# A change to a kernel

A Trainium2 kernel in raw Bass. Each change is traced through the code before it is run; then its result is given, and at the end why.

## The inputs

From the reference program:

~~~python
D_MODEL = 2048
BATCH = 1
SEQ = 256
DEPTH = 2
DEC_BATCH = 8
DEC_SEQ = 8
PAST_LEN = 2048
PAGE_SIZE = 128
N_MIXERS = 2
N_DELTA_LAYERS = (DEPTH + 1) // N_MIXERS
N_POOL_LAYERS = DEPTH // N_MIXERS
EXPAND = 2
D_INNER = EXPAND * D_MODEL
HEAD_DIM = 128
N_QK_HEADS = D_MODEL // HEAD_DIM
N_V_HEADS = D_INNER // HEAD_DIM
QK_DIM = N_QK_HEADS * HEAD_DIM
CONV_WIDTH = 4
CONV_DIM = 2 * QK_DIM + D_INNER
DELTA_IN_DIM = CONV_DIM + D_INNER + 2 * N_V_HEADS
CHUNK = 64
POOL_WINDOWS = (2, 4, 8, 16)
N_POOL_GROUPS = len(POOL_WINDOWS)
POOL_GROUP_DIM = D_INNER // N_POOL_GROUPS
POOL_BUF = max(POOL_WINDOWS) - 1
NORM_EPS = 1e-6
kernel_name = 'hybrid_gated_delta_pool_decoder_step'
_drawn_inputs = setup_inputs
def setup_inputs(seed: int = 0) -> dict:
    key = jax.random.key(seed)
    ks = jax.random.split(key, 20)
    f32 = jnp.float32
    nd, npl = N_DELTA_LAYERS, N_POOL_LAYERS
    dt = jnp.exp(jax.random.uniform(ks[7], (nd, N_V_HEADS), f32, np.log(1e-3), np.log(1e-1)))
    return {
        'x_prompt': jax.random.normal(ks[0], (BATCH, SEQ, D_MODEL), f32),
        'x_sample': jax.random.normal(ks[1], (DEC_BATCH, DEC_SEQ, D_MODEL), f32),
        'state_delta': 0.1 * jax.random.normal(ks[2], (nd, DEC_BATCH, N_V_HEADS, HEAD_DIM, HEAD_DIM), f32),
        'cache_conv': jax.random.normal(ks[3], (nd, DEC_BATCH, CONV_WIDTH - 1, CONV_DIM), f32),
        'cache_pool': jax.random.normal(ks[4], (npl, DEC_BATCH, POOL_BUF, D_INNER), f32),
        'norm_w': 1.0 + 0.02 * jax.random.normal(ks[5], (DEPTH, D_MODEL), f32),
        'final_norm_w': 1.0 + 0.02 * jax.random.normal(ks[6], (D_MODEL,), f32),
        'delta_w_in': jax.random.normal(ks[8], (nd, D_MODEL, DELTA_IN_DIM), f32) * D_MODEL ** -0.5,
        'delta_conv_w': jax.random.normal(ks[9], (nd, CONV_WIDTH, CONV_DIM), f32) * CONV_WIDTH ** -0.5,
        'delta_a_log': jnp.log(jax.random.uniform(ks[10], (nd, N_V_HEADS), f32, 1.0, 16.0)),
        'delta_dt_bias': dt + jnp.log(-jnp.expm1(-dt)),
        'delta_o_norm_w': 1.0 + 0.02 * jax.random.normal(ks[11], (nd, HEAD_DIM), f32),
        'delta_w_out': jax.random.normal(ks[12], (nd, D_INNER, D_MODEL), f32) * D_INNER ** -0.5,
        'pool_w_in': jax.random.normal(ks[13], (npl, D_MODEL, 2 * D_INNER), f32) * D_MODEL ** -0.5,
        'pool_w_group': jax.random.normal(ks[14], (npl, N_POOL_GROUPS, POOL_GROUP_DIM, POOL_GROUP_DIM), f32) * POOL_GROUP_DIM ** -0.5,
        'pool_scale': 1.0 + 0.02 * jax.random.normal(ks[15], (npl, D_INNER), f32),
        'pool_w_out': jax.random.normal(ks[16], (npl, D_INNER, D_MODEL), f32) * D_INNER ** -0.5,
    }
def setup_inputs(seed=0):
    import zlib
    import numpy as np
    out = dict(_drawn_inputs(seed))
    spreads = {}
    factors = {'final_norm_w': 2.789, 'delta_o_norm_w': 4.822, 'pool_scale': 6.801}
    for name, (base, spread) in spreads.items():
        noise = np.random.default_rng([zlib.crc32(name.encode()), seed]).standard_normal(out[name].shape)
        drawn = base * np.exp(spread * noise) if base else spread * noise
        out[name] = __import__('jax').numpy.asarray(drawn.astype(out[name].dtype))
    for name, factor in factors.items():
        out[name] = (out[name] * factor).astype(out[name].dtype)
    return out
~~~

## The kernel

This version passes the check below. Parts that the changes do not touch are left out, as marked.

~~~python
import concourse.bass as bass
from concourse import mybir
P = 128
NPT, NSEQ, SLEN = 256, 8, 8
T = NPT + NSEQ * SLEN
DM, DI = 2048, 4096
KT = DM // P
NH = DM // P
QKV = 2 * DM + DI
TAPS = 4
SW = SLEN + TAPS - 1
S_AT = NPT + TAPS - 1
CW = S_AT + NSEQ * SW
CV = CW - (TAPS - 1)
# ... lines 15 to 20 left out
EPS = 1e-6
# ... lines 22 to 24 left out
PK = 4
LEAD = 2
# ... lines 27 to 29 left out
HEADS = 4
# ... lines 31 to 36 left out
GC, NBETA, HBETA, NBE, EGC, DEC = (5 * k for k in range(6))
EGL = 30
def build(nc, x_prompt, x_sample, state_delta, cache_conv, cache_pool, norm_w, final_norm_w, delta_w_in,
          delta_conv_w, delta_a_log, delta_dt_bias, delta_o_norm_w, delta_w_out, pool_w_in, pool_w_group,
          pool_scale, pool_w_out, y_prompt, y_sample, new_sd_p, new_cc_p, new_cp_p, new_sd_s, new_cc_s, new_cp_s):
    def place(at, name, shape, dt=F32):
        size = 1 if dt == U8 else 4
        for n in shape:
            size *= n
        t = nc.alloc_sbuf_tensor_at(name, [P] + list(shape), dt, offset=at[0])
        at[0] += (size + 31) // 32 * 32
        return t
# ... lines 49 to 55 left out
    ident = place(m, "ident", [P])
    ones = place(m, "ones", [P])
    mask_p = place(m, "mask_p", [P])
    mask_s = place(m, "mask_s", [P])
# ... lines 60 to 63 left out
    convw = place(m, "convw", [NH, 4, TAPS])
    table = place(m, "table", [NH, 50])
    small = place(m, "small", [64])
    shared = m[0]
    a = [shared]
    convin = place(a, "convin", [4, CW])
    zraw = place(a, "zraw", [2, T])
    cc_in = place(a, "cc_in", [4, P])
# ... lines 72 to 78 stand in the diff
    k_t = place(a, "k_t", [3, P])
    qk_r = place(a, "qk_r", [3, P])
    vb = place(a, "vb", [5, P])
    dec = place(a, "dec", [5, P])
# ... lines 83 to 89 left out
    s_s = place(a, "s_s", [NSEQ, 2, P])
    s_p = place(a, "s_p", [2, P])
# ... lines 92 to 94 left out
    kq_in = place(a, "kq_in", [2, NSEQ * SLEN])
    ksqs = place(a, "ksqs", [2, P])
# ... lines 97 to 102 stand in the diff
    sq = place(g, "sq", [4, T])
# ... lines 104 to 141 left out
    ps = nc.alloc_psum_tensor("ps", [P, 8, 512], F32)
    D0, D1, D2, D3 = (ps[:, n, :] for n in (4, 5, 6, 7))
    ht_dram = nc.dram_tensor("ht_save", (P, KT * T), F32, kind="Internal").ap()
    gc_dram = nc.dram_tensor("gc_rows", (NH * 5, P), F32, kind="Internal").ap()
    sems = {}
    def E(name):
        if name not in sems:
            sems[name] = nc.alloc_semaphore(name)
        return sems[name]
    w_in = delta_w_in[0].rearrange("(k p) c -> p k c", p=P)
# ... lines 152 to 155 left out
    def rounds(eng, n):
        for e in ENG:
            eng.wait_ge(E(f"{e}_round"), n)
# ... lines 159 to 171 left out
    def load(sp, n, slot, halves):
        if not (isinstance(n, int) and n < 4):
            sp.wait_ge(E("w_hi"), n - 3)
            sp.wait_ge(E("w_lo"), n - 3)
        for dst, src in halves:
            sp.dma_start(dst, src).then_inc(E(f"w_landed{slot}"), 16)
    def one_block(slot, w3, k0, c1):
        dst = wraw[:, slot, :].rearrange("p (k c) -> p k c", k=PK)
        return ((dst[:, 0:2, :], w3[:, k0:k0 + 2, bass.ds(c1, 256)]),
                (dst[:, 2:4, :], w3[:, k0 + 2:k0 + 4, bass.ds(c1, 256)]))
    def split_hi(act, n, slot, width=1024):
# ... lines 183 to 185 left out
        nc.scalar.activation(whi[:, slot, 0:width], wraw[:, slot, 0:width], ACT.Copy).then_inc(E("w_hi"), 1)
    def split_lo(dve, n, slot, width=1024):
        dve.wait_ge(E("w_hi"), n + 1)
        nc.vector.tensor_tensor(wlo[:, slot, 0:width], wraw[:, slot, 0:width], whi[:, slot, 0:width].bitcast(F32),
                                ALU.subtract).then_inc(E("w_lo"), 1)
    def k_tile(slot, k_w, hi, lo, k_x, pair, first, last):
        mm = nc.tensor.matmul
        for h in range(2):
            w = slice(256 * k_w + P * h, 256 * k_w + P * h + P)
            o = ps[:, 2 * pair + h, 0:T]
            mm(o, whi[:, slot, w], hi[:, k_x, :], start=first, stop=False)
# ... lines 197 to 203 stand in the diff
            def two_blocks(slot, k0, c1, c2):
                dst = wraw[:, slot, :].rearrange("p (k c) -> p k c", k=PK)
                return ((dst[:, :, 0:P], w_in[:, k0:k0 + PK, bass.ds(c1, P)]),
                        (dst[:, :, P:2 * P], w_in[:, k0:k0 + PK, bass.ds(c2, P)]))
# ... lines 208 to 217 left out
            sp.dma_start(gvec[:, 0, :], delta_a_log[0].partition_broadcast(P)).then_inc(E("gvec_in"), 16)
            sp.dma_start(gvec[:, 1, :], delta_dt_bias[0].partition_broadcast(P)).then_inc(E("gvec_in"), 16)
# ... lines 220 to 223 left out
            def cache_rows(i):
                cc = cache_conv[0].rearrange("b r c -> (b r) c")
# ... lines 226 to 249 stand in the diff
            for t in (ident, mask_p, tri_p, blk_s):
                gp.memset(t[:], 0.0 if t in (ident, mask_p) else 1.0).then_inc(E("consts"), 1)
            gp.memset(ones[:], 1.0).then_inc(E("consts"), 1)
# ... lines 253 to 260 left out
            keep_where(ident[:], ident[:], 0, [[-1, P]], 1, 1.0, ALU.not_equal).then_inc(E("ident"), 1)
# ... lines 262 to 294 left out
            def delta(n):
                rounds(pool, n)
                pool.wait_ge(E("ident"), 1)
                for u in range(5):
                    last = gp.tensor_tensor(xm[:, u, :], ident[:], ones[:], ALU.mult)
                last.then_inc(E("x_init"), 1)
                pool.wait_ge(E("sum_sb"), n)
                gp.tensor_tensor(small[:, 8:14], small[:, 0:6], minushalf[:, 0:6], ALU.pow).then_inc(E("rnorm"), 1)
                pool.wait_ge(E("rnorm"), n)
                pool.wait_ge(E("cur"), n)
                gp.tensor_tensor(small[:, 16:20].rearrange("p (v c) -> p v c", v=2),
                                 small[:, 8:10].rearrange("p (o c) -> p o c", o=1).to_broadcast([P, 2, 2]),
                                 cur[:, EGC:EGC + 4].rearrange("p (v c) -> p v c", v=2), ALU.mult)
                gp.tensor_tensor(small[:, 20:21], small[:, 10:11], cur[:, EGC + 4:EGC + 5], ALU.mult).then_inc(E("rqe"), 1)
                pool.wait_ge(E("dec"), n)
                pool.wait_ge(E("qk_r"), n)
                for v in range(2):
                    gp.tensor_tensor(amat[:, 2 * v:2 * v + 2, :], qk_r[:, 0:2, :], dec[:, 2 * v:2 * v + 2, :], ALU.mult)
                gp.tensor_tensor(amat[:, 4, :], qk_r[:, 2, :], dec[:, 4, :], ALU.mult).then_inc(E("a_mat"), 1)
                pool.wait_ge(E("k_tok"), n)
                gp.tensor_tensor(k_m[:], k_tok[:, 2:3, :].to_broadcast([P, NSEQ, P]), wide(seqmask[:], NSEQ), ALU.mult
                                 ).then_inc(E("k_m"), 1)
                pool.wait_ge(E("ksqs_ps"), n)
                sv = s_s[:].rearrange("p b v c -> p (b v) c")
                gp.tensor_tensor(sv, sv, wide(cur[:, EGL + 4:EGL + 20], 16), ALU.mult).then_inc(E("s_scaled"), 1)
                pool.wait_ge(E("osum_sb"), n)
                gp.tensor_tensor(small[:, 32:37], small[:, 24:29], minushalf[:, 0:5], ALU.pow).then_inc(E("ro"), 1)
                pool.wait_ge(E("ro"), n)
                gp.tensor_tensor(small[:, 40:41], ones[:, 0:1], ones[:, 0:1], ALU.mult).then_inc(E("pool_round"), 1)
# ... lines 324 to 327 left out
        def _(act):
# ... lines 329 to 368 left out
            def loop_of(i):
                return not isinstance(i, int)
            def qk_evac(i, used):
# ... lines 372 to 377 left out
            def v_evac(i, used):
                act.wait_ge(E("w_used"), used)
                if loop_of(i):
                    act.wait_ge(E("conv"), i * 16)
                sc.activation(convin[:, 2:4, TAPS - 1:S_AT], ps[:, 2:4, 0:NPT], ACT.Copy)
                sc.activation(conv_strips(convin, 2, 4, TAPS - 1, SLEN), toks(ps[:, 2:4, NPT:T]), ACT.Copy
                              ).then_inc(E("v_evac"), 1)
            def z_evac(i, used):
                act.wait_ge(E("w_used"), used)
                if loop_of(i):
                    act.wait_ge(E("gate"), i)
                sc.activation(zraw[:], ps[:, 0:2, 0:T], ACT.Copy).then_inc(E("z_evac"), 1)
            def cc_evac(i):
                if loop_of(i):
# ... lines 392 to 398 stand in the diff
                    act.wait_ge(E("cc_o"), i)
                act.wait_ge(E("qk_evac"), i + 1)
                act.wait_ge(E("v_evac"), i + 1)
                sc.activation(tail[:, :, 0:24].rearrange("p n (b r) -> p n b r", b=NSEQ),
                              conv_strips(convin, 0, 4, SLEN, TAPS - 1), ACT.Copy)
                sc.activation(tail[:, :, 24:27], convin[:, :, NPT:NPT + 3], ACT.Copy).then_inc(E("tail"), 1)
            def cc_store(i):
                if loop_of(i):
# ... lines 407 to 454 stand in the diff
                act.wait_ge(E("kn_ps"), n)
                sc.activation(k_t[:], blocks(D3[:, 0:384], 3), ACT.Copy)
                sc.activation(kq_in[:, 0, :], D3[:, 256:320], ACT.Copy)
                sc.activation(kq_in[:, 1, :], samp[:, 0, 0:64], ACT.Copy).then_inc(E("k_t"), 1)
# ... lines 459 to 462 left out
                sc.activation(a_t[:, 0:4, :], blocks(D2, 4), ACT.Copy)
                sc.activation(a_t[:, 4, :], D3[:, 0:P], ACT.Copy).then_inc(E("a_t"), 1)
# ... lines 465 to 472 stand in the diff
                    copy_units(ym, "y", k < S_LEVELS)
# ... lines 474 to 482 stand in the diff
                sc.activation(u_m[:, 0:2, :], blocks(D2[:, 0:256], 2), ACT.Copy).then_inc(E("u1"), 1)
                split(10)
                act.wait_ge(E("o_all"), n)
# ... lines 486 to 499 stand in the diff
            act.wait_ge(E("x_lo"), KT)
            act.wait_ge(E("ht_saved"), 16)
            act.wait_ge(E("conv_zero"), 1)
# ... lines 503 to 509 left out
            for j in range(10, 12 + LEAD):
# ... lines 511 to 530 stand in the diff
            for k in range(1, KT, 2):
# ... lines 532 to 618 left out
            v.tensor_scalar(blocks(gct[:], NH), table[:, :, GC:GC + 5], -1.0, None, ALU.mult).then_inc(E("gct"), 1)
            dve.wait_ge(E("g_pe"), 3)
            v.tensor_copy(gcr[0:80, :], D1[0:80, 0:P]).then_inc(E("gcr"), 1)
# ... lines 622 to 669 stand in the diff
                for u in range(5):
                    last = v.scalar_tensor_tensor(lmat[:, u, :], D0[:, P * (u % 2 if u < 4 else 2):P * (u % 2 if u < 4 else 2) + P],
                                                  cur[:, NBETA + u:NBETA + u + 1], dec[:, u, :], ALU.mult, ALU.mult)
                last.then_inc(E("l_mat"), 1)
                dve.wait_ge(E("qk_ps"), n)
                v.tensor_tensor(qk_r[:], blocks(D1[:, 0:384], 3), wide(small[:, 8:11], 3), ALU.mult).then_inc(E("qk_r"), 1)
                dve.wait_ge(E("c_all"), 1)
                dve.wait_ge(E("x_init"), n)
                dve.wait_ge(E("l_mat"), n)
                v.copy_predicated(xm[:], level[:, 0:1, :].to_broadcast([P, 5, P]), lmat[:]).then_inc(E("x"), 1)
                for k in range(1, LEVELS):
# ... lines 681 to 684 left out
                    last = v.copy_predicated(xm[:, 0:4, :], level[:, k:k + 1, :].to_broadcast([P, 4, P]), blocks(D2, 4))
# ... lines 686 to 691 stand in the diff
                        v.scalar_tensor_tensor(vb[:, 4, :], D3[:, 256:384], cur[:, NBE + 4:NBE + 5], vb[:, 4, :], ALU.mult, ALU.add
# ... lines 693 to 698 stand in the diff
                    r = slice(64 * q, 64 * q + 64)
                    last = v.tensor_scalar(ud_s[r, q, :], u_m[r, 2, :], cur[r, DEC + 4:DEC + 5], None, ALU.mult)
                last.then_inc(E("ud_s"), 1)
                dve.wait_ge(E("au0_ps"), n)
# ... lines 703 to 708 stand in the diff
                    u = 2 * q + 1
                    last = v.scalar_tensor_tensor(vb[:, u, :], D1[:, P * q:P * q + P], cur[:, NBE + u:NBE + u + 1], vb[:, u, :],
                                                  ALU.mult, ALU.add)
                last.then_inc(E("r1"), 1)
                for q in range(2):
# ... lines 714 to 719 stand in the diff
                dve.wait_ge(E("au1_ps"), n)
                dve.wait_ge(E("o1"), n)
                v.tensor_tensor(o_m[:, 1:4:2, :], blocks(D0[:, 0:256], 2), o_m[:, 1:4:2, :], ALU.add).then_inc(E("o_all"), 1)
                dve.wait_ge(E("s1_ps"), n)
                for q in range(2):
# ... lines 725 to 730 stand in the diff
                dve.wait_ge(E("s_scaled"), n)
                for q in range(4):
# ... lines 733 to 738 stand in the diff
                dve.wait_ge(E("ot_ps"), n)
                b = branch[:, bass.ds(d * 2, 2), :]
                v.scalar_tensor_tensor(b[:, :, 0:NPT], blocks(D0, 2), vecs[:, V_O:V_O + 1], gate[:, :, 0:NPT], ALU.mult, ALU.mult)
                v.scalar_tensor_tensor(b[:, :, NPT:T], blocks(D1[:, 0:P], 2), vecs[:, V_O:V_O + 1], gate[:, :, NPT:T],
                                       ALU.mult, ALU.mult).then_inc(E("dve_round"), 1)
# ... lines 744 to 753 stand in the diff
            tr = nc.tensor.transpose
            def one(out, lhsT, rhs):
                return mm(out, lhsT, rhs, start=True, stop=True)
            pe.wait_ge(E("ident"), 1)
            pe.wait_ge(E("x_in"), 48)
            for k in range(KT):
# ... lines 760 to 764 left out
                tr(b[:, 2 * P:T], xtok[0:64, 2, P * k:P * k + P], ident[0:64, 0:64]).then_inc(E("tiles_t"), 1)
# ... lines 766 to 795 left out
            def project(i, at, count):
                for p in range(at, at + count):
                    job, k = p // KT, p % KT
                    n = i * 12 + (HEADS + p // PK)
                    if k == 0 and not isinstance(i, int):
                        pe.wait_ge(E(("z_evac", "v_evac", "qk_evac")[job]), i if job < 2 else i + 1)
                    if k == 0 and isinstance(i, int) and job == 2:
                        pe.wait_ge(E("qk_evac"), 1)
                    if k % PK == 0:
                        pe.wait_ge(E("w_lo"), n + 1)
                    last = k_tile((p // PK) % 4, k % PK, xhi, xlo, k, job % 2, k == 0, k == KT - 1)
                    if k % PK == PK - 1:
# ... lines 808 to 814 stand in the diff
                pe.wait_ge(E("ident"), 1)
# ... lines 816 to 820 left out
            one(D1[:, 0:64], shift[:], gtail[:]).then_inc(E("g_pe"), 1)
# ... lines 822 to 827 left out
            one(D3[:, 0:256], ones[0:64, :], gsb[0:64, :, :].rearrange("p b h -> p (b h)")).then_inc(E("g_pe"), 1)
            project(0, 16, 8)
            pe.wait_ge(E("gct"), 1)
            tr(D1[0:80, 0:P], gct[:], ident[:]).then_inc(E("g_pe"), 1)
# ... lines 832 to 835 left out
            pe.wait_ge(E("cc_evac"), 1)
            cache_out(0)
            project(0, 40, 8)
# ... lines 839 to 852 stand in the diff
                tr(D1[:, 3 * P:4 * P], samp[:, 2, :], ident[:])
# ... lines 854 to 859 stand in the diff
                    last = tr(D3[:, P * u:P * u + P], k_tok[:, u, :], ident[:])
# ... lines 861 to 863 left out
                pe.wait_ge(E("sum_sb"), n)
# ... lines 865 to 886 left out
                pe.wait_ge(E("a_mat"), n)
                turned(D2, D3, amat, "at_ps", True)
                for k in range(1, LEVELS):
# ... lines 890 to 894 left out
                    if k == 1:
# ... lines 896 to 903 stand in the diff
                        pe.wait_ge(E("state_landed"), n * 32)
# ... lines 905 to 910 left out
                    if k == 3:
                        pe.wait_ge(E("ksqs"), n)
# ... lines 913 to 922 stand in the diff
                for q, u in enumerate((0, 2, 4)):
                    last = one(D1[:, P * q:P * q + P], ym[:, u, :], vb[:, u, :])
# ... lines 925 to 931 left out
                one(D0[:, 0:256], k_tok[:, 0, :], ud[:].rearrange("p v c -> p (v c)")).then_inc(E("s0_ps"), 1)
                fill(1)
                pe.wait_ge(E("s0"), n)
# ... lines 935 to 940 stand in the diff
                for q, u in enumerate((1, 3)):
                    last = one(D2[:, P * q:P * q + P], ym[:, u, :], vb[:, u, :])
# ... lines 943 to 949 left out
                pe.wait_ge(E("o1"), n)
# ... lines 951 to 961 stand in the diff
                fill(1)
# ... lines 963 to 968 stand in the diff
                def fill(count):
                    count = 48 - at[0] if count is None else count
# ... lines 971 to 973 left out
            with pe.Fori(1, NH) as i:
                fill = beside(i)
                def cached_landed(i=i):
                    pe.wait_ge(E("cc_landed"), i * 48 + 48)
                def cached_in(i=i):
                    cache_in(i)
# ... lines 980 to 990 stand in the diff
        for k in range(tiles):
            act.wait_ge(E("xnorm"), KT * r + k + 1)
            nc.scalar.activation(xhi[:, k, :], xn[:, k % 4, :], ACT.Copy).then_inc(E("x_hi"), 1)
    def norm_scale(dve, r):
        dve.wait_ge(E("ssum"), 10 * r)
        nc.vector.tensor_scalar(rb2[:], D0[:, 0:T], 1.0 / DM, EPS, ALU.mult, ALU.add).then_inc(E("ms"), 1)
# ... lines 997 to 1154 left out
    with nc.Block() as block:
# ... lines 1156 to 1188 left out
        def _(act):
# ... lines 1190 to 1192 left out
            for gi in range(NG):
                base, g4 = POOL + 40 * gi, 4 * gi
                def split(t, q):
                    split_hi(act, t * 8 + (base + LEAD + q), (LEAD + q) % 4)
# ... lines 1197 to 1231 left out
        def _(dve):
# ... lines 1233 to 1235 left out
            for gi, win in enumerate(WINDOWS):
                base, g4 = POOL + 40 * gi, 4 * gi
                adds = gi + 1
                def split(t, q):
                    split_lo(dve, t * 8 + (base + LEAD + q), (LEAD + q) % 4)
# ... lines 1241 to 1357 left out
~~~

## The check

Each version is built for the chip and then run in the instruction-level simulator with its race detector on. The run must end, and the outputs must be finite and agree with the reference within bounds. A version can fail by a data race, a semaphore race, a deadlock, NaN or inf, wrong values, a read of memory that it has not written, or a refusal by the build. The simulator fills memory that was never written with NaN and refuses most reads of bytes that still belong to an earlier tile.

## Change 1, to the kernel above

~~~diff
--- before.py
+++ after.py
@@ -72,7 +72,7 @@
     cc_out = place(a, "cc_out", [4, P])
     tail = place(a, "tail", [4, 27])
     silu = place(a, "silu", [4, CV])
-    th = place(a, "th", [4, CV])
+    convout = place(a, "convout", [4, CV])
     gate = place(a, "gate", [2, T])
     samp = place(a, "samp", [3, P])
     k_tok = place(a, "k_tok", [3, P])
@@ -97,6 +97,7 @@
     o_m = amat
     cur = place(a, "cur", [50])
     cwcur = place(a, "cwcur", [4, TAPS])
+    gc_next = place(a, "gc_next", [5])
     g = [shared]
     ht = place(g, "ht", [KT, T])
     xtok = place(g, "xtok", [3, DM])
@@ -197,7 +198,7 @@
             mm(o, whi[:, slot, w], lo[:, k_x, :], start=False, stop=False)
             done = mm(o, wlo[:, slot, w], hi[:, k_x, :], start=False, stop=last)
         return done
-    sq_tok = th[:].rearrange("p n c -> p (n c)")[:, 0:768].rearrange("p (m c) -> p m c", m=2)
+    sq_tok = convout[:].rearrange("p n c -> p (n c)")[:, 0:768].rearrange("p (m c) -> p m c", m=2)
     with nc.Block() as block:
         @block.sync
         def _(sp):
@@ -226,24 +227,81 @@
                 for n0, n1, c0 in ((0, 1, i * P), (1, 2, i * P + DM), (2, 4, i * 256 + 2 * DM)):
                     sp.dma_start(cc_in[0:24, n0:n1, :].rearrange("p n c -> p (n c)"), cc[:, bass.ds(c0, (n1 - n0) * P)]
                                  ).then_inc(E("cc_landed"), 16)
-            def head_weights(i, n):
-                for j in range(4):
-                    load(sp, n + j, j, two_blocks(j, PK * j, i * P, i * P + DM))
-                for j in range(4):
-                    load(sp, n + (4 + j), j, one_block(j, w_in, PK * j, i * 256 + 2 * DM))
-                if isinstance(i, int):
-                    sp.wait_ge(E("x_lo"), KT)
-                    sp.wait_ge(E("ht_saved"), 16)
-                    cache_rows(i)
-                for j in range(4):
-                    load(sp, n + (8 + j), j, one_block(j, w_in, PK * j, i * 256 + QKV))
-            head_weights(0, HEADS)
-            with sp.Fori(1, NH) as i:
+            def head_piece(i, n, j):
+                load(sp, n + j, j % 4, two_blocks(j, PK * j, i * P, i * P + DM) if j < 4 else
+                     one_block(j % 4, w_in, PK * (j % 4), i * 256 + (2 * DM if j < 8 else QKV)))
+            def decays(d):
+                sp.dma_start(dec[:].rearrange("p u c -> p (u c)"),
+                             gc_dram.rearrange("r c -> (r c)")[bass.ds(d * (5 * P), 5 * P)].partition_broadcast(P)
+                             ).then_inc(E("dec_landed"), 16)
+            def states_in(d):
+                sd = state_delta[0].rearrange("b h d e -> d h b e")
+                for v in range(2):
+                    sp.dma_start(s_s[:, :, v, :], sd[:, bass.ds(d * 2 + v, 1), :, :].rearrange("d h b e -> d (h b) e")
+                                 ).then_inc(E("state_landed"), 16)
+            def states_out(d):
+                sp.wait_ge(E("sp_final"), d + 1)
+                sp.wait_ge(E("ss_sum"), d * 4 + 4)
+                sp.dma_start(new_sd_p[0, 0].rearrange("h d e -> d h e")[:, bass.ds(d * 2, 2), :], s_p[:]
+                             ).then_inc(E("delta_out"), 16)
+                sdo = new_sd_s[0].rearrange("b h d e -> d h b e")
+                for v in range(2):
+                    sp.dma_start(sdo[:, bass.ds(d * 2 + v, 1), :, :].rearrange("d h b e -> d (h b) e"), s_s[:, :, v, :]
+                                 ).then_inc(E("delta_out"), 16)
+            def cache_store(i):
+                sp.wait_ge(E("cc_out"), i + 1)
+                s_rows, p_rows = new_cc_s[0].rearrange("b r c -> (b r) c"), new_cc_p[0, 0]
+                for n0, n1, c0 in ((0, 1, i * P), (1, 2, i * P + DM), (2, 4, i * 256 + 2 * DM)):
+                    v = cc_out[:, n0:n1, :].rearrange("p n c -> p (n c)")
+                    sp.dma_start(s_rows[:, bass.ds(c0, (n1 - n0) * P)], v[0:24, :]).then_inc(E("cc_dma"), 16)
+                    sp.dma_start(p_rows[:, bass.ds(c0, (n1 - n0) * P)], v[24:27, :]).then_inc(E("cc_dma"), 16)
+            for j in range(8):
+                head_piece(0, HEADS, j)
+            sp.wait_ge(E("x_lo"), KT)
+            sp.wait_ge(E("ht_saved"), 16)
+            cache_rows(0)
+            for j in range(8, 12):
+                head_piece(0, HEADS, j)
+            for j in range(2):
+                head_piece(1, HEADS + 12, j)
+            sp.wait_ge(E("table"), 1)
+            sp.wait_ge(E("delta_out"), 16)
+            decays(0)
+            states_in(0)
+            sp.wait_ge(E("cc_t"), 1)
+            cache_rows(1)
+            for j in range(2, 4):
+                head_piece(1, HEADS + 12, j)
+            cache_store(0)
+            for j in range(4, 12):
+                if j == 10:
+                    sp.wait_ge(E("l_mat"), 1)
+                    sp.wait_ge(E("a_mat"), 1)
+                    decays(1)
+                head_piece(1, HEADS + 12, j)
+            with sp.Fori(2, NH) as i:
                 sp.wait_ge(E("cc_t"), i)
                 cache_rows(i)
-                head_weights(i, i * 12 + HEADS)
+                for j in range(12):
+                    if j == 4:
+                        cache_store(i - 1)
+                    if j == 5:
+                        states_out(i - 2)
+                    if j == 7:
+                        sp.wait_ge(E("delta_out"), i * 48 - 32)
+                        states_in(i - 1)
+                    if j == 10:
+                        sp.wait_ge(E("l_mat"), i)
+                        sp.wait_ge(E("a_mat"), i)
+                        decays(i)
+                    head_piece(i, i * 12 + HEADS, j)
             for j in range(4):
                 load(sp, OUT_A + j, j, one_block(j, w_out, PK * j, 0))
+            cache_store(NH - 1)
+            states_out(NH - 2)
+            sp.wait_ge(E("delta_out"), 48 * (NH - 1) + 16)
+            states_in(NH - 1)
+            states_out(NH - 1)
         @block.gpsimd
         def _(pool):
             gp = nc.gpsimd
@@ -392,7 +450,7 @@
                     act.wait_ge(E("conv"), i * 16)
                 act.wait_ge(E("cc_t"), i + 1)
                 sc.activation(conv_strips(convin, 0, 4, 0, TAPS - 1),
-                              D3[:, 0:96].rearrange("p (n b r) -> p n b r", n=4, b=NSEQ), ACT.Copy
+                              D0[:, 384:480].rearrange("p (n b r) -> p n b r", n=4, b=NSEQ), ACT.Copy
                               ).then_inc(E("cc_evac"), 1)
             def cc_tail(i):
                 if loop_of(i):
@@ -407,48 +465,35 @@
                     act.wait_ge(E("cc_dma"), i * 96)
                 act.wait_ge(E("cc_o"), i + 1)
                 sc.activation(cc_out[0:27, :, :], blocks(D3[0:27, :], 4), ACT.Copy).then_inc(E("cc_out"), 1)
-                act.wait_ge(E("cc_out"), i + 1)
-                s_rows, p_rows = new_cc_s[0].rearrange("b r c -> (b r) c"), new_cc_p[0, 0]
-                for n0, n1, c0 in ((0, 1, i * P), (1, 2, i * P + DM), (2, 4, i * 256 + 2 * DM)):
-                    v = cc_out[:, n0:n1, :].rearrange("p n c -> p (n c)")
-                    act.dma_start(s_rows[:, bass.ds(c0, (n1 - n0) * P)], v[0:24, :]).then_inc(E("cc_dma"), 16)
-                    act.dma_start(p_rows[:, bass.ds(c0, (n1 - n0) * P)], v[24:27, :]).then_inc(E("cc_dma"), 16)
             def copy_units(dst, name, samples):
                 last = sc.activation(dst[:, 0:4, :], blocks(D0, 4), ACT.Copy)
                 if samples:
                     last = sc.activation(dst[:, 4, :], D1[:, 0:P], ACT.Copy)
                 last.then_inc(E(name), 1)
-            def delta(n, d, split, cached):
-                act.wait_ge(E("delta_out"), 16)
-                rounds(act, n)
-                act.dma_start(dec[:].rearrange("p u c -> p (u c)"),
-                              gc_dram.rearrange("r c -> (r c)")[bass.ds(d * (5 * P), 5 * P)].partition_broadcast(P)
-                              ).then_inc(E("dec_landed"), 16)
-                split(0)
-                act.wait_ge(E("conv"), n * 16 - 2)
-                sc.activation(th[:, 0:2, :], silu[:, 0:2, :], ACT.Tanh, scale=0.5).then_inc(E("th_qk"), 1)
-                act.wait_ge(E("conv"), n * 16)
-                sc.activation(th[:, 2:4, :], silu[:, 2:4, :], ACT.Tanh, scale=0.5).then_inc(E("th_v"), 1)
+            def decays(n):
                 act.wait_ge(E("diff"), n)
                 sc.activation(dec[:], dec[:], ACT.Exp).then_inc(E("dec"), 1)
-                split(1)
-                if loop_of(n):
-                    act.wait_ge(E("delta_out"), n * 48 - 32)
-                elif n > 1:
-                    act.wait_ge(E("delta_out"), 48 * n - 32)
-                sd = state_delta[0].rearrange("b h d e -> d h b e")
-                for v in range(2):
-                    act.dma_start(s_s[:, :, v, :], sd[:, bass.ds(d * 2 + v, 1), :, :].rearrange("d h b e -> d (h b) e")
-                                  ).then_inc(E("state_landed"), 16)
+            def delta(n, split, cached, next_decays):
+                rounds(act, n)
+                act.wait_ge(E("conv"), n * 16 - 8)
+                sc.activation(silu[:, 0:2, :], convout[:, 0:2, :], ACT.Tanh, scale=0.5).then_inc(E("th_qk"), 1)
+                act.wait_ge(E("conv"), n * 16)
+                sc.activation(silu[:, 2:4, :], convout[:, 2:4, :], ACT.Tanh, scale=0.5).then_inc(E("th_v"), 1)
+                split(0)
                 act.wait_ge(E("silu"), n)
                 for q in range(2):
                     sc.activation(samp[:, q, :].rearrange("p (o b s) -> p o b s", o=2, b=NSEQ),
                                   sample_cols(q, q + 1).to_broadcast([P, 2, NSEQ, SLEN]), ACT.Copy)
                 sc.activation(samp[:, 2, :].rearrange("p (o b s) -> p o b s", o=2, b=NSEQ), sample_cols(2, 4), ACT.Copy
                               ).then_inc(E("samp"), 1)
-                act.wait_ge(E("samp"), n)
-                sc.activation(sq_tok[:, :, 0:NPT], silu[:, 0:2, 0:NPT], ACT.Square)
-                sc.activation(sq_tok[:, :, NPT:384], samp[:, 0:2, :], ACT.Square).then_inc(E("qk_sq"), 1)
+                split(1)
+                act.wait_ge(E("kv_ps"), n)
+                for q, bank in ((1, D1), (0, D0)):
+                    for u in range(3):
+                        last = sc.activation(sq_tok[:, q, P * u:P * u + P], bank[:, P * u:P * u + P], ACT.Square,
+                                             accum_out=small[:, 54 + 3 * q + u:55 + 3 * q + u])
+                last.then_inc(E("qk_sq"), 1)
+                cached()
                 act.wait_ge(E("z_evac"), n)
                 sc.activation(gate[:], zraw[:], ACT.Tanh, scale=0.5).then_inc(E("z_tanh"), 1)
                 split(2)
@@ -465,8 +510,6 @@
                 for k in range(1, LEVELS):
                     act.wait_ge(E("lp"), (n - 1) * (LEVELS - 1) + k)
                     copy_units(p1, "p", k < S_LEVELS)
-                    if k == 6:
-                        cached()
                     if k != 3:
                         split({1: 4, 2: 5, 4: 6, 5: 7, 6: 8}[k])
                     act.wait_ge(E("xt"), (n - 1) * LEVELS + (k + 1))
@@ -474,9 +517,14 @@
                     if k == 3:
                         act.wait_ge(E("ksqs_ps"), n)
                         sc.activation(ksqs[:], blocks(D3[:, 0:256], 2), ACT.Copy).then_inc(E("ksqs"), 1)
+                next_decays()
                 act.wait_ge(E("u0_ps"), n)
                 sc.activation(u_m[:], blocks(D1[:, 0:384], 3), ACT.Copy).then_inc(E("u0"), 1)
                 act.wait_ge(E("s0_ps"), n)
+                if loop_of(n):
+                    act.wait_ge(E("delta_out"), n * 48 - 32)
+                elif n > 1:
+                    act.wait_ge(E("delta_out"), 48 * n - 32)
                 sc.activation(s_p[:], blocks(D0[:, 0:256], 2), ACT.Copy).then_inc(E("s0"), 1)
                 split(9)
                 act.wait_ge(E("u1_ps"), n)
@@ -486,14 +534,6 @@
                 for u in range(5):
                     sc.activation(p1[:, u, :], o_m[:, u, :], ACT.Square, accum_out=small[:, 48 + u:49 + u]
                                   ).then_inc(E("osq"), 1)
-                act.wait_ge(E("sp_final"), n)
-                act.dma_start(new_sd_p[0, 0].rearrange("h d e -> d h e")[:, bass.ds(d * 2, 2), :], s_p[:]
-                              ).then_inc(E("delta_out"), 16)
-                act.wait_ge(E("ss_sum"), n * 4)
-                sdo = new_sd_s[0].rearrange("b h d e -> d h b e")
-                for v in range(2):
-                    act.dma_start(sdo[:, bass.ds(d * 2 + v, 1), :, :].rearrange("d h b e -> d (h b) e"), s_s[:, :, v, :]
-                                  ).then_inc(E("delta_out"), 16)
                 split(11)
                 act.wait_ge(E("osq"), n * 5)
                 sc.activation(small[:, 60:61], ones[:, 0:1], ACT.Copy).then_inc(E("act_round"), 1)
@@ -511,20 +551,21 @@
                 split_hi(act, HEADS + j, j % 4)
             z_evac(0, HEADS + 12)
             act.wait_ge(E("t_exp"), 1)
-            sc.activation(cwcur[:, 0, 0:1], ones[:, 0:1], ACT.Copy).then_inc(E("act_round"), 1)
+            decays(1)
+            sc.activation(small[:, 61:62], ones[:, 0:1], ACT.Copy).then_inc(E("act_round"), 1)
             with act.Fori(1, NH) as i:
                 def split(j, i=i):
                     split_hi(act, i * 12 + (HEADS + LEAD + j), (LEAD + j) % 4)
                     if j == 3:
                         qk_evac(i, i * 12 + (HEADS + 4))
-                    if j == 8:
+                    if j == 7:
                         v_evac(i, i * 12 + (HEADS + 8))
                         cc_tail(i)
-                    if j == 10:
+                    if j == 9:
                         cc_store(i)
-                delta(i, i - 1, split, lambda i=i: cc_evac(i))
+                delta(i, split, lambda i=i: cc_evac(i), lambda i=i: decays(i + 1))
                 z_evac(i, i * 12 + (HEADS + 12))
-            delta(NH, NH - 1, lambda j: None, lambda: None)
+            delta(NH, lambda j: None, lambda: None, lambda: None)
         @block.vector
         def _(dve):
             v = nc.vector
@@ -622,48 +663,55 @@
             dve.wait_ge(E("t_exp"), 1)
             v.tensor_tensor(table[:, :, NBE:NBE + 5], table[:, :, NBETA:NBETA + 5], table[:, :, EGC:EGC + 5], ALU.mult
                             ).then_inc(E("table"), 1)
-            def delta(n, d, split):
+            def conv_weights(i):
+                v.tensor_copy(cwcur[:], convw[:, bass.ds(i, 1), :, :].rearrange("p h q t -> p (h q) t"))
+                v.tensor_copy(gc_next[:], table[:, bass.ds(i, 1), GC:GC + 5].rearrange("p h c -> p (h c)")
+                              ).then_inc(E("next"), 1)
+            def conv(i, half, j):
+                done = i * 16 + 8 * half
+                if j == 0:
+                    dve.wait_ge(E("next"), i + 1)
+                    dve.wait_ge(E("cc_evac"), i + 1)
+                    dve.wait_ge(E("v_evac" if half else "qk_evac"), i + 1)
+                    dve.wait_ge(E("conv_zero"), 1)
+                for q in range(2 * half, 2 * half + 2):
+                    if j == 0:
+                        ins = v.tensor_scalar(convout[:, q, :], convin[:, q, 0:CV], cwcur[:, q, 0:1], None, ALU.mult)
+                    else:
+                        dve.wait_ge(E("conv"), done + (2 * (j - 1) + q % 2 + 1))
+                        ins = v.scalar_tensor_tensor(convout[:, q, :], convin[:, q, j:j + CV], cwcur[:, q, j:j + 1],
+                                                     convout[:, q, :], ALU.mult, ALU.add)
+                    ins.then_inc(E("conv"), 1)
+            def decay_exponents(i):
+                dve.wait_ge(E("dec_landed"), i * 16 + 16)
+                for u in range(5):
+                    last = v.scalar_tensor_tensor(dec[:, u, :], dec[:, u, :], gc_next[:, u:u + 1],
+                                                  mask_p[:] if u < 4 else mask_s[:], ALU.add, ALU.add)
+                last.then_inc(E("diff"), 1)
+            def delta(n, d, split, conv_next, weights_next, decays_next):
                 rounds(dve, n)
                 dve.wait_ge(E("table"), 1)
-                v.tensor_copy(cur[:], table[:, bass.ds(d, 1), :].rearrange("p h c -> p (h c)"))
-                v.tensor_copy(cwcur[:], convw[:, bass.ds(d, 1), :, :].rearrange("p h q t -> p (h q) t")).then_inc(E("cur"), 1)
+                v.tensor_copy(cur[:], table[:, bass.ds(d, 1), :].rearrange("p h c -> p (h c)")).then_inc(E("cur"), 1)
+                weights_next()
+                dve.wait_ge(E("th_qk"), n)
+                v.scalar_tensor_tensor(silu[:, 0:2, :], silu[:, 0:2, :], 1.0, convout[:, 0:2, :], ALU.add, ALU.mult)
+                dve.wait_ge(E("th_v"), n)
+                v.scalar_tensor_tensor(silu[:, 2:4, :], silu[:, 2:4, :], 1.0, convout[:, 2:4, :], ALU.add, ALU.mult
+                                       ).then_inc(E("silu"), 1)
                 split(0)
+                split(1)
                 dve.wait_ge(E("cur"), n)
-                dve.wait_ge(E("qk_evac"), n)
-                dve.wait_ge(E("v_evac"), n)
-                dve.wait_ge(E("cc_evac"), n)
-                dve.wait_ge(E("conv_zero"), 1)
-                for j in range(TAPS):
-                    for q in range(4):
-                        if j == 0:
-                            ins = v.tensor_scalar(silu[:, q, :], convin[:, q, 0:CV], cwcur[:, q, 0:1], None, ALU.mult)
-                        else:
-                            dve.wait_ge(E("conv"), (n - 1) * 16 + (4 * (j - 1) + q + 1))
-                            ins = v.scalar_tensor_tensor(silu[:, q, :], convin[:, q, j:j + CV], cwcur[:, q, j:j + 1],
-                                                         silu[:, q, :], ALU.mult, ALU.add)
-                        ins.then_inc(E("conv"), 1)
-                dve.wait_ge(E("dec_landed"), n * 16)
-                for u in range(5):
-                    last = v.scalar_tensor_tensor(dec[:, u, :], dec[:, u, :], cur[:, GC + u:GC + u + 1],
-                                                  mask_p[:] if u < 4 else mask_s[:], ALU.add, ALU.add)
-                last.then_inc(E("diff"), 1)
-                split(1)
-                dve.wait_ge(E("th_qk"), n)
-                v.scalar_tensor_tensor(silu[:, 0:2, :], th[:, 0:2, :], 1.0, silu[:, 0:2, :], ALU.add, ALU.mult)
-                dve.wait_ge(E("th_v"), n)
-                v.scalar_tensor_tensor(silu[:, 2:4, :], th[:, 2:4, :], 1.0, silu[:, 2:4, :], ALU.add, ALU.mult
-                                       ).then_inc(E("silu"), 1)
-                dve.wait_ge(E("z_tanh"), n)
-                v.scalar_tensor_tensor(gate[:], gate[:], 1.0, zraw[:], ALU.add, ALU.mult).then_inc(E("gate"), 1)
-                dve.wait_ge(E("sums_ps"), n)
-                v.tensor_scalar(small[:, 0:3], D0[:, 0:3], float(P), 4 * P * EPS, ALU.mult, ALU.add)
-                v.tensor_scalar(small[:, 3:6], D0[:, 3:6], 4 * EPS, None, ALU.add).then_inc(E("sum_sb"), 1)
                 dve.wait_ge(E("kv_ps"), n)
                 v.tensor_tensor(vb[:, 0:4, :], blocks(D2, 4), wide(cur[:, HBETA:HBETA + 4], 4), ALU.mult)
+                dve.wait_ge(E("qk_sq"), n)
+                v.tensor_scalar(small[:, 0:3], small[:, 54:57], float(P), 4 * P * EPS, ALU.mult, ALU.add)
+                v.tensor_scalar(small[:, 3:6], small[:, 57:60], 4 * EPS, None, ALU.add).then_inc(E("sum_sb"), 1)
                 v.tensor_scalar(vb[:, 4, :], D1[:, 384:512], cur[:, HBETA + 4:HBETA + 5], None, ALU.mult).then_inc(E("vb"), 1)
                 split(2)
                 dve.wait_ge(E("rnorm"), n)
                 v.tensor_tensor(k_tok[:], blocks(D1[:, 0:384], 3), wide(small[:, 11:14], 3), ALU.mult).then_inc(E("k_tok"), 1)
+                dve.wait_ge(E("z_tanh"), n)
+                v.scalar_tensor_tensor(gate[:], gate[:], 1.0, zraw[:], ALU.add, ALU.mult).then_inc(E("gate"), 1)
                 split(3)
                 dve.wait_ge(E("kk_ps"), n)
                 dve.wait_ge(E("dec"), n)
@@ -686,6 +734,8 @@
                     if k < S_LEVELS:
                         last = v.copy_predicated(xm[:, 4, :], level[:, k, :], D3[:, 0:P])
                     last.then_inc(E("x"), 1)
+                    if k >= 3:
+                        conv_next(0, k - 3)
                     if k == 4:
                         dve.wait_ge(E("ksqs_t"), n)
                         dve.wait_ge(E("rqe"), n)
@@ -693,6 +743,7 @@
                                                ).then_inc(E("r4"), 1)
                         v.tensor_scalar(o_m[:, 4, :], D3[:, 384:512], small[:, 20:21], None, ALU.mult).then_inc(E("o4"), 1)
                 split(8)
+                decays_next()
                 dve.wait_ge(E("u0"), n)
                 v.tensor_tensor(ud[:], u_m[:, 0:2, :], wide(cur[:, DEC:DEC + 4:2], 2), ALU.mult).then_inc(E("ud0"), 1)
                 for q in range(2):
@@ -703,6 +754,7 @@
                 dve.wait_ge(E("o4"), n)
                 v.tensor_copy(o_m[:, 0:4:2, :], blocks(D2[:, 0:256], 2))
                 v.tensor_tensor(o_m[:, 4, :], D2[:, 256:384], o_m[:, 4, :], ALU.add).then_inc(E("o_c0"), 1)
+                conv_next(1, 0)
                 split(9)
                 dve.wait_ge(E("ksqs1"), n)
                 for q in range(2):
@@ -714,6 +766,7 @@
                     last = v.tensor_scalar(o_m[:, 2 * q + 1, :], D1[:, 256 + P * q:384 + P * q], small[:, 17 + 2 * q:18 + 2 * q],
                                            None, ALU.mult)
                 last.then_inc(E("o1"), 1)
+                conv_next(1, 1)
                 dve.wait_ge(E("u1"), n)
                 dve.wait_ge(E("s0_ps"), n)
                 v.tensor_tensor(ud[:], u_m[:, 0:2, :], wide(cur[:, DEC + 1:DEC + 5:2], 2), ALU.mult).then_inc(E("ud1"), 1)
@@ -725,6 +778,7 @@
                     last = v.scalar_tensor_tensor(s_p[:, q, :], s_p[:, q, :], cur[:, EGL + 2 + q:EGL + 3 + q],
                                                   D1[:, P * q:P * q + P], ALU.mult, ALU.add)
                 last.then_inc(E("sp_final"), 1)
+                conv_next(1, 2)
                 split(10)
                 dve.wait_ge(E("osq"), n * 5)
                 v.tensor_scalar(small[:, 24:29], small[:, 48:53], 1.0 / P, EPS, ALU.mult, ALU.add).then_inc(E("osum_sb"), 1)
@@ -733,6 +787,7 @@
                     dve.wait_ge(E("ss_ps"), (n - 1) * 4 + (q + 1))
                     w = s_s[:, 2 * q:2 * q + 2, :, :].rearrange("p b v c -> p (b v c)")
                     v.tensor_tensor(w, (D2, D3)[q % 2], w, ALU.add).then_inc(E("ss_sum"), 1)
+                conv_next(1, 3)
                 split(11)
                 dve.wait_ge(E("ro"), n)
                 v.tensor_tensor(o_m[:], o_m[:], wide(small[:, 32:37], 5), ALU.mult).then_inc(E("on"), 1)
@@ -744,10 +799,16 @@
             for j in range(6, 12 + LEAD):
                 split_lo(dve, HEADS + j, j % 4)
             dve.wait_ge(E("table"), 1)
+            conv_weights(0)
+            for half in range(2):
+                for j in range(TAPS):
+                    conv(0, half, j)
+            decay_exponents(0)
             v.tensor_copy(small[:, 62:63], ones[:, 0:1]).then_inc(E("dve_round"), 1)
             with dve.Fori(1, NH) as i:
-                delta(i, i - 1, lambda j, i=i: split_lo(dve, i * 12 + (HEADS + LEAD + j), (LEAD + j) % 4))
-            delta(NH, NH - 1, lambda j: None)
+                delta(i, i - 1, lambda j, i=i: split_lo(dve, i * 12 + (HEADS + LEAD + j), (LEAD + j) % 4),
+                      lambda half, j, i=i: conv(i, half, j), lambda i=i: conv_weights(i), lambda i=i: decay_exponents(i))
+            delta(NH, NH - 1, lambda j: None, lambda half, j: None, lambda: None, lambda: None)
         @block.tensor
         def _(pe):
             mm = nc.tensor.matmul
@@ -808,7 +869,7 @@
                         last.then_inc(E("w_used"), 1)
             def cache_in(i):
                 for q in range(4):
-                    last = tr(D3[:, 24 * q:24 * q + 24], cc_in[0:24, q, :], ident[0:24, 0:24])
+                    last = tr(D0[:, 384 + 24 * q:408 + 24 * q], cc_in[0:24, q, :], ident[0:24, 0:24])
                 last.then_inc(E("cc_t"), 1)
             def cache_out(i):
                 pe.wait_ge(E("tail"), i + 1)
@@ -839,14 +900,14 @@
             pe.wait_ge(E("gcr"), 1)
             pe.wait_ge(E("cc_out"), 1)
             one(D2[:, 0:1], ident[:], ones[:, 0:1]).then_inc(E("pe_round"), 1)
-            def delta(n, fill, cached_landed, cached_in, cached_out):
+            def delta(n, fill, cached_landed, cached_in, cached_out, cached_gone):
                 fill(12)
                 rounds(pe, n)
-                pe.wait_ge(E("qk_sq"), n)
-                for q in range(2):
-                    for u in range(3):
-                        last = one(D0[:, 3 * q + u:3 * q + u + 1], sq_tok[:, q, P * u:P * u + P], ones[:, 0:1])
-                last.then_inc(E("sums_ps"), 1)
+                cached_landed()
+                pe.wait_ge(E("samp"), n)
+                tr(D0[:, 0:P], silu[:, 0, 0:P], ident[:])
+                tr(D0[:, P:2 * P], silu[:, 0, P:2 * P], ident[:])
+                tr(D0[:, 2 * P:3 * P], samp[:, 0, :], ident[:])
                 tr(D1[:, 0:P], silu[:, 1, 0:P], ident[:])
                 tr(D1[:, P:2 * P], silu[:, 1, P:2 * P], ident[:])
                 tr(D1[:, 2 * P:3 * P], samp[:, 1, :], ident[:])
@@ -854,6 +915,7 @@
                 for u in range(4):
                     last = tr(D2[:, P * u:P * u + P], silu[:, 2 + u // 2, P * (u % 2):P * (u % 2) + P], ident[:])
                 last.then_inc(E("kv_ps"), 1)
+                cached_in()
                 fill(3)
                 pe.wait_ge(E("k_tok"), n)
                 for u in range(3):
@@ -896,8 +958,6 @@
                         pe.wait_ge(E("a_t"), n)
                     units(D2, D3, p1, xm, f"lx{k}", s)
                     fill(1)
-                    if k == 5:
-                        cached_landed()
                     pe.wait_ge(E("x"), (n - 1) * LEVELS + (k + 1))
                     turned(D0, D1, xm, "xt", s)
                     if k == 2:
@@ -913,10 +973,6 @@
                         for q in range(2):
                             last = tr(D3[:, 256 + P * q:384 + P * q], ksqs[:, q, :], ident[:])
                         last.then_inc(E("ksqs_t"), 1)
-                    if k == 5:
-                        pe.wait_ge(E("ident"), 1)
-                        pe.wait_ge(E("o4"), n)
-                        cached_in()
                     fill(1)
                 pe.wait_ge(E("y"), n * LEVELS)
                 pe.wait_ge(E("r4"), n)
@@ -935,6 +991,7 @@
                 sp2 = s_p[:].rearrange("p v c -> p (v c)")
                 one(D1[:, 0:256], k_t[:, 1, :], sp2)
                 one(D1[:, 256:512], silu[:, 0, P:2 * P], sp2).then_inc(E("ksqs1"), 1)
+                cached_out()
                 fill(1)
                 pe.wait_ge(E("r1"), n)
                 pe.wait_ge(E("o_c0"), n)
@@ -951,11 +1008,12 @@
                 one(D1[:, 0:256], k_tok[:, 1, :], ud[:].rearrange("p v c -> p (v c)")).then_inc(E("s1_ps"), 1)
                 pe.wait_ge(E("k_m"), n)
                 pe.wait_ge(E("ud_s"), n)
-                cached_out()
                 for q in range(4):
                     if q >= 2:
                         pe.wait_ge(E("ss_sum"), (n - 1) * 4 + (q - 1))
                     bank = (D2, D3)[q % 2]
+                    if q == 1:
+                        cached_gone()
                     for b in range(2):
                         last = one(bank[:, 256 * b:256 * b + 256], k_m[:, 2 * q + b, :], ud_s[:].rearrange("p v c -> p (v c)"))
                     last.then_inc(E("ss_ps"), 1)
@@ -963,6 +1021,7 @@
                 pe.wait_ge(E("on"), n)
                 pe.wait_ge(E("sp_final"), n)
                 turned(D0, D1, o_m, "ot_ps", True)
+                one(D2[:, 0:1], ident[:], ones[:, 0:1]).then_inc(E("pe_round"), 1)
                 fill(None)
             def beside(i):
                 at = [0]
@@ -980,11 +1039,10 @@
                 def cached_out(i=i):
                     pe.wait_ge(E("cc_evac"), i + 1)
                     cache_out(i)
+                def cached_gone(i=i):
                     pe.wait_ge(E("cc_out"), i + 1)
-                delta(i, fill, cached_landed, cached_in, cached_out)
-                one(D2[:, 0:1], ident[:], ones[:, 0:1]).then_inc(E("pe_round"), 1)
-            delta(NH, lambda count: None, lambda: None, lambda: None, lambda: None)
-            one(D2[:, 0:1], ident[:], ones[:, 0:1]).then_inc(E("pe_round"), 1)
+                delta(i, fill, cached_landed, cached_in, cached_out, cached_gone)
+            delta(NH, lambda count: None, lambda: None, lambda: None, lambda: None, lambda: None)
     def norm_act(act, r, tiles):
         act.wait_ge(E("ms"), r + 1)
         nc.scalar.activation(rb2[:], rb2[:], ACT.Sqrt).then_inc(E("rms"), 1)
~~~

### Trace

1. Hunks in order.
 - `th` becomes `convout`, the same [4, CV]; `gc_next` [5] is added; `sq_tok` now aliases `convout`.
 - SP takes over the decay, state and conv-cache DMAs (`dec_landed`, `state_landed`, `delta_out`, `cc_dma`).
 - ACT: `cc_evac` reads D0[:,384:480] instead of D3[:,0:96]. Squares come from D0/D1 with `accum_out` in `small[54:60]`. `decays` is split off, `v_evac` moves to split 7 and `cc_store` to split 9.
 - DVE: the conv of head i is spread through delta i (`next`, `conv`), and decay exponents are made one head ahead.
 - PE: q is transposed into D0, `cache_in` writes D0 just after `kv_ps`, `cache_out` follows `ksqs1`, `cached_gone` is at q == 1, and `pe_round` precedes `fill(None)`.

2. Sizes: CW = 259 + 88 = 347 and CV = 344. `sq_tok` covers 768 of 1376 elements of `convout`: rows 0 and 1 and 80 elements of row 2. `gc_next` adds 32 bytes, so no space sum is needed.

3. Does anyone still need `convout` when ACT overwrites it with squares? ACT waits `kv_ps`, PE waited `samp`, and ACT made `samp` after `silu`, which is the DVE read. The next DVE write is `conv_next(0, 0)` at k = 3, after `dve.wait_ge(E("qk_sq"), n)`. Both directions are ordered.

4. `conv` counts: for head i, half h, the base is 16i + 8h with two increments per tap. At j = 1, q%2 = 0 the wait is base + 1, the tap-0 write of that row; at j = 3 it is base + 5 and base + 6. ACT waits 16n - 8 and 16n, where head n - 1 ends at 16n. `conv_weights(0)` gives `next` = 1, then i + 1 for `conv(i)`. These agree at i = 0, 1, 15.

5. Statistics: q = 0 fills 54..56 and q = 1 fills 57..59, each written before DVE reads it. ACT's and DVE's markers sit at 60..62 and `osq` uses 48..52. Head-dimension sums along the free axis of the token-major tiles match the old ones column products. Values hold.

6. `delta_out`: the first 16 comes from the row store, then 48 per `states_out`. SP in trip i issues `states_out(i - 2)`, making 16 + 48(i - 1) = 48i - 32, which is the wait before `states_in(i - 1)` and ACT's wait before writing `s_p`. For i = 2 it is 64; at the end 48·15 + 16 = 736, equal to ACT's n = 16 value. `state_landed` is 32n at delta n. `s_s` and `s_p` are protected.

7. `dec`: SP waits `l_mat` i and `a_mat` i, the DVE and Pool readers, then loads; DVE waits 16i + 16; `diff` becomes i + 1; ACT waits that in `decays(i + 1)`. In the prologue SP waits `table` and `delta_out` 16 instead of every round. The full list of overlaid early buffers is left out, so nothing is concluded from it.

8. Could SP block the weights needed to release it? Pieces 0 and 1 of head 1 are loaded before the `table` wait, so the prologue splits through 13 can finish. In trip i, `cache_store(i - 1)` and `states_out(i - 2)` wait on delta i - 1, finished without piece 4. The j = 10 wait is on `l_mat`, which precedes split 8, the user of piece 10. No cycle appears.

9. PE and splits: `fill(12)` needs pieces 0 to 2. Piece 2 is split(0), after `silu`, which needs only `pe_round` n, now given before `fill(None)`. `fill(3)` needs piece 3, split(1), before `kv_ps` on both engines. Moving `v_evac` to split 7 needs 32 fills by k = 5; part of the fill calls is left out, so that margin cannot be counted.

10. `cached_out` on D3: the removed `o4` wait guarded DVE's read of D3[:,256:512]. DVE issues `o4` at k = 4 and `x` for k = 5 and 6 later in its FIFO; PE waits those x counts before reaching `cache_out`. ACT's D3 read is closed by `cached_gone` before q == 1 writes D3.

11. `cached_in` on D0: PE issues `last.then_inc(E("kv_ps"), 1)` and next `cached_in()`, four transposes into D0[:,384:480] over all 128 partitions. Meanwhile ACT, released by `act.wait_ge(E("kv_ps"), n)`, runs `sc.activation(sq_tok[:, q, ...], bank[...], ACT.Square, ...)` on D1, then D0[:,0:384]. Is there a wait between? PE's only nearby wait is `cached_landed()`, placed before the q transposes; `qk_sq` is awaited by DVE, not by PE here. The columns are disjoint, but D0 is one 2 KiB bank. The Trainium skill states for PSUM that a TensorE write and a ScalarE read of one bank and quadrant at once collide even at disjoint columns, and that guarding must go by bank and quadrant.

12. Does issue order help? ACT reads D1 first, which delays its D0 reads by three activations, but that is timing and no semaphore. The old placement had `pe.wait_ge(E("o4"), n)` before writing D3[:,0:96], closing DVE's read of D3[:,384:512] in the same bank; the new placement has no counterpart. It recurs for i = 1 to 15.

13. After that, `cc_evac` reads D0 through `cc_t`; it precedes `k_t` on ACT's queue. Whether PE's next D0 write waits `k_t` is in left-out lines.

14. Forecast: counts and the printed waits hold in the places traced. The one uncovered pair is PE's cache transposes into D0 against ACT's squares out of D0, an unordered bank conflict, so a data race is the likely first failure. The bytes are disjoint and reading D1 first makes actual overlap improbable, but neither is an order.

Verdict before the run: it fails with a data race (chance of passing: 42 in 100).

### Result

The version failed with a data race.

~~~text
PsumBankConflict: PSUM bank conflict (core 0): Activation READ(ps) and the earlier PE WRITE(ps) both use PSUM bank 4, partitions 0-31, and nothing orders them: the earlier instruction is PE instruction #604 and engine Activation is only synchronized with PE instructions through #600.
Prior Instruction I-2507 :  PE Matmult out=[dt.float32@ps_set+2504:[[4096, 128], [1, 24]]] in=[dt.float32@ident_55_set:[[128, 24], [1, 24]], dt.float32@cc_in_68_set+384:[[512, 24], [1, 128]]] start_tensor_calc=True stop_tensor_calc=True is_transpose=True tile_size=(32, 128) tile_position=(0, 0)  update:S[cc_t]++1
Current Instruction I-909 : ACT Activation out=[dt.float32@convout_72_set:[[1376, 128], [1, 128]], dt.float32@small_65_set+54:[[64, 128], [1, 1]]] in=[dt.float32@ps_set+2048:[[4096, 128], [1, 128]], 0, 1, 0] func=ActivationFunctionType.Square 
~~~

## Trying a fix

Step 11 found this pair. ps_set+2504 is D0 column 456, the q = 3 transpose of cache_in, updating cc_t; ps_set+2048 is D0 column 0, ACT's Square. ACT's kv_ps wait covers PE only through #600. Issuing cached_in() before kv_ps puts #604's write under that wait.

~~~diff
--- before.py
+++ after.py
@@ -909,4 +909,5 @@
                 tr(D0[:, P:2 * P], silu[:, 0, P:2 * P], ident[:])
                 tr(D0[:, 2 * P:3 * P], samp[:, 0, :], ident[:])
+                cached_in()
                 tr(D1[:, 0:P], silu[:, 1, 0:P], ident[:])
                 tr(D1[:, P:2 * P], silu[:, 1, P:2 * P], ident[:])
@@ -916,5 +917,4 @@
                     last = tr(D2[:, P * u:P * u + P], silu[:, 2 + u // 2, P * (u % 2):P * (u % 2) + P], ident[:])
                 last.then_inc(E("kv_ps"), 1)
-                cached_in()
                 fill(3)
                 pe.wait_ge(E("k_tok"), n)
~~~

All four cache transposes now precede the PE instruction that increments kv_ps, so ACT's existing wait orders them before its D0 reads. No count changes, no space is added, and cached_landed() still comes first, so no wait cycle arises. The next PE write of D0 likely waits for k_t, which follows cc_evac on ACT. What remains is a later fault hidden by this one, such as the fill margin behind v_evac at split 7. Chance of passing: 77 in 100.

The patched version passed the check.

The run confirms that the pair in D0 was the only thing failing the check; the patched version was not run on a chip. The patch cures the fault by order and adds no wait. It gives up the overlap of the four cache transposes with the work that `kv_ps` releases. The forecast's "likely waits for k_t" was a guess at left-out lines.

## Why change 1 failed

The deciding rule is in the Trainium skill's PSUM page: accesses by two engines are guarded by bank and quadrant, not by column. D0 is `ps[:, 4, :]`, one bank, and a semaphore increment does not cover what its engine issues after it. Matmuls complete in program order.

Before the change the squares read `silu` and `samp` in SBUF, and the cache transposes wrote D3 behind `pe.wait_ge(E("o4"), n)`.

On a chip, overlapping accesses would raise a collision error and could corrupt the squares. ACT's three D1 reads come first, so whether they overlap is unclear and not run.

The trace in hindsight. Steps 11 and 12 decided it and hold on the conflict: the bank counts, and reading D1 first is not ordering. Step 11 is false in calling `cached_landed()` PE's only nearby wait: `pe.wait_ge(E("samp"), n)` stands after it, also before the q transposes, and it does not order the squares either.

Step 9 is false in "which needs only `pe_round` n": `silu` needs `th_qk` and `th_v`, whose ACT instructions wait for `rounds(act, n)`, a loop over all of `ENG`, and for `conv` up to 16n.

Steps 7, 9 and 13 left doubts on unprinted lines: the early overlaid buffers, the 32 fills before `v_evac`, and the next D0 write after `cc_evac`. The patched version keeps those arrangements, so the check settles them for the simulator.

To carry over. When PSUM work moves to another bank or past a semaphore increment, list every engine that the increment releases and compare banks and 32-partition quadrants, not columns. Where two engines share both, a wait must order them. A write issued after the increment is not covered by it.
